# A change to a kernel

A Trainium2 kernel in Tile for eight cores. Each change is traced through the code before it is run; then its result is given, and at the end why.

## The inputs

From the reference program:

~~~python
D_MODEL = 2048
BATCH = 1
SEQ = 512
DEPTH = 2
HEAD_DIM_A = 128
N_HEADS_A = D_MODEL // (2 * HEAD_DIM_A)
WIDTH_A = N_HEADS_A * HEAD_DIM_A
CONV_K = 5
CHUNK = 64
WIDTH_B = D_MODEL // 2
S5_GROUP_CH = 16
N_GROUPS_B = WIDTH_B // S5_GROUP_CH
S5_STATE = 64
DT_MIN = 0.001
DT_MAX = 0.1
RMS_EPS = 1e-6
COL_QKV = 3 * WIDTH_A
COL_ZA = WIDTH_A
COL_BETA = 2 * N_HEADS_A
COL_ALPHA = 2 * N_HEADS_A
COL_U = WIDTH_B
COL_ZB = WIDTH_B
COL_GATES = 2 * D_MODEL
PROJ_WIDTH = COL_QKV + COL_ZA + COL_BETA + COL_ALPHA + COL_U + COL_ZB + COL_GATES
SPLIT_POINTS = list(np.cumsum([COL_QKV, COL_ZA, COL_BETA, COL_ALPHA, COL_U, COL_ZB]).tolist())
kernel_name = "hybrid_gdn_s5_bidir_encoder"
~~~

The reference program's inputs, by name, type and shape, before any split over the cores:

~~~text
x: bfloat16 [1, 512, 2048]
ln_g: bfloat16 [2, 2048]
w_in: bfloat16 [2, 2048, 10272]
conv_w: bfloat16 [2, 5, 3072]
a_log: bfloat16 [2, 2, 8]
dt_bias: bfloat16 [2, 2, 8]
head_norm_g: bfloat16 [2, 128]
lam_re: bfloat16 [2, 2, 64, 64]
lam_im: bfloat16 [2, 2, 64, 64]
log_dt: bfloat16 [2, 2, 64]
b_re: bfloat16 [2, 2, 64, 64, 16]
b_im: bfloat16 [2, 2, 64, 64, 16]
c_re: bfloat16 [2, 2, 64, 16, 64]
c_im: bfloat16 [2, 2, 64, 16, 64]
d_skip: bfloat16 [2, 1024]
w_glu: bfloat16 [2, 1024, 1024]
b_glu: bfloat16 [2, 1024]
w_pa: bfloat16 [2, 1024, 2048]
w_pb: bfloat16 [2, 1024, 2048]
b_gate: bfloat16 [2, 4096]
w_out: bfloat16 [2, 2048, 2048]
final_g: bfloat16 [2048]
~~~

## The kernel

This version passes the check below. Parts that the changes do not touch are left out, as marked.

~~~python
# ... lines 1 to 4 stand in the diff
import concourse.tile as tile
from concourse import mybir
BF = mybir.dt.bfloat16
F32 = mybir.dt.float32
ALU = mybir.AluOpType
AF = mybir.ActivationFunctionType
L = 512
D = 2048
EPS = 1e-6
GROUPS = [list(range(8))]
MAGIC = 12582912.0
# ... lines 16 to 20 left out
PAY = 1032
# ... lines 22 to 57 left out
def _const_sm():
# ... lines 59 to 62 left out
    for lv in range(7):
        b = 1 << lv
        low = ((i // (2 * b)) == (j // (2 * b))) & ((i // b) % 2 == 1) & ((j // b) % 2 == 0)
        cols.append(ident - low)
        cols.append(ident - low.T)
    return np.concatenate(cols, axis=1).astype(ml_dtypes.bfloat16)
def _const_f32():
    cols = [
        np.broadcast_to(np.arange(9)[None, :], (128, 9)),
        np.broadcast_to(np.arange(64)[None, :], (128, 64)),
# ... lines 73 to 84 stand in the diff
            for t in self.tasks:
                if any(n not in self.flags for n in t[3]):
                    continue
                r = max([t[2]] + [self.flags[n] for n in t[3]])
                late = max(0.0, r - self.pe - 0.05)
                if t[0] == 4 and self.dve - self.pe > 1.2:
                    late = max(late, self.dve - self.pe - 1.2)
                key = (late, t[0])
                if best is None or key < best[0]:
                    best = (key, t, r)
# ... lines 95 to 101 stand in the diff
            pe, dve, act, lat = (y.get(k, 0.0) for k in ("pe", "dve", "act", "lat"))
            end = r
            if pe:
                end = max(self.pe, r) + pe
                self.pe = end
            if dve:
                end = max(end + 0.1, self.dve) + dve
                self.dve = end
            if act:
                end = max(end + 0.1, self.act) + act
                self.act = end
            t[2] = end + (lat or 0.15)
            t[3] = tuple(y.get("need", ()))
            for s in y.get("set", ()):
                self.flags[s] = t[2]
def kernel(tc: tile.TileContext, ins: dict, outs: list) -> None:
    nc = tc.nc
    V, S, G, T = nc.vector, nc.scalar, nc.gpsimd, nc.tensor
# ... lines 120 to 122 left out
    with ExitStack() as st:
        wp = st.enter_context(tc.tile_pool(name="wp", bufs=1))
        cp = st.enter_context(tc.tile_pool(name="cp", bufs=1))
        ap_ = st.enter_context(tc.tile_pool(name="ap", bufs=1))
        sp = st.enter_context(tc.tile_pool(name="sp", bufs=2))
        pf = st.enter_context(tc.tile_pool(name="pf", bufs=2, space=bass.MemoryType.PSUM))
        pg = st.enter_context(tc.tile_pool(name="pg", bufs=4, space=bass.MemoryType.PSUM))
        p5 = st.enter_context(tc.tile_pool(name="p5", bufs=1, space=bass.MemoryType.PSUM))
        pp_ = st.enter_context(tc.tile_pool(name="pp", bufs=1, space=bass.MemoryType.PSUM))
        def bank(pool, name="bk"):
            return pool.tile([128, 512], F32, tag="b", name=name)
        def bankb(pool, name="bkb"):
            return pool.tile([128, 1024], BF, tag="b", name=name)
        def tt(eng, o, a, b, op):
            return eng.tensor_tensor(out=o, in0=a, in1=b, op=op)
        def ts(eng, o, a, s1, op0, s2=None, op1=None):
            if op1 is None:
                return eng.tensor_scalar(out=o, in0=a, scalar1=s1, scalar2=None, op0=op0)
# ... lines 141 to 151 stand in the diff
        S.dma_start(out=lnp[:], in_=ins["ln_g"].rearrange("l (j p) -> (l j) p", p=128))
        xin = ap_.tile([128, 4, 256], BF, name="xin", tag="w3")
        for h in range(2):
            nc.sync.dma_start(out=xin[:, 2 * h:2 * h + 2], in_=ins["x"][0, h * 256:(h + 1) * 256].rearrange("(c p) d -> p c d", p=128))
# ... lines 156 to 163 stand in the diff
        oneb = cb[:, 896:1024]
        W = {}
        def load(l, nm, gate=False):
            if nm == "ba":
                shape, src = [128, 16, 32], ins["w_in"][l].rearrange("(k p) n -> p k n", p=128)[:, :, 4096:4128]
            elif nm in WIN:
                off, width = WIN[nm]
                shape = [128, 16, width]
                src = ins["w_in"][l].rearrange("(k p) n -> p k n", p=128)[:, :, bass.ds(pid * width + off, width)]
            elif nm == "w_glu":
                shape, src = [128, 8, 128], ins[nm][l].rearrange("(k p) n -> p k n", p=128)
            elif nm in ("w_pa", "w_pb"):
                shape, src = [128, 8, 256], ins[nm][l].rearrange("(k p) n -> p k n", p=128)
            else:
                shape, src = [128, 16, 256], ins["w_out"][l].rearrange("(k p) n -> p k n", p=128)
            t = wp.tile(shape, BF, name=f"w_{nm}{l}", tag="w_" + WTAG.get(nm, nm))
            if gate:
                G.memset(t[0:1, 0, 0:2], 0.0)
            nc.sync.dma_start(out=t[:], in_=src)
            W[nm, l] = t
# ... lines 184 to 210 stand in the diff
        fgb = cp.tile([128, 256], BF, name="fgb")
        xT = cp.tile([128, 2, 512], F32, name="xT")
        lng_t = cp.tile([128, 4], F32, name="lng")
        ps = bankb(pp_)
        T.transpose(out=ps[:, 0:4], in_=lnp[:, :], identity=idb[0:4, 0:4])
        V.tensor_copy(out=lng_t[:], in_=ps[:, 0:4])
        lng5 = cp.tile([128, 4], F32, name="lng5")
        ts(V, lng5[:], lng_t[:], 0.5, ALU.mult)
        lng = lambda l, j: lng_t[:, 2 * l + j:2 * l + j + 1]
        ones1 = cp.tile([128, 1], BF, name="ones1")
        V.memset(ones1[:], 1.0)
# ... lines 222 to 228 stand in the diff
                self.mine = ap_.tile([128, PAY], BF, name="mine", tag="mine")
                self.sq = ap_.tile([128, 2, 512], BF, name="sq", tag="z")
                self.ev = [ap_.tile([128, 8, 512], BF, name=f"ev0_{l}", tag="ev0"), ap_.tile([128, 8, PAY - 512], BF, name=f"ev1_{l}", tag="ev1")]
            def send(self, j, cc):
                mine, ev = self.mine, self.ev
# ... lines 234 to 241 left out
                return cc.remote_dma_broadcast_einops(ev[j][:], mine[:, lo:hi], remote_sem=cc.sems[j], repeat="R p f -> S p R f")
        def gather(t, name, tag):
            e = ap_.tile([128, 8, 512], BF, name=name, tag=tag)
            with tc.collective(replica_groups=GROUPS, shared_outs=[e[:]], sems=1) as cc:
                i = cc.remote_dma_broadcast_einops(e[:], t[:], remote_sem=cc.sems[0], repeat="R p f -> S p R f")
# ... lines 247 to 249 left out
        with tc.collective(replica_groups=GROUPS, shared_outs=[e[:] for e in sx.ev], sems=2) as cc:
            iv = []
            for j in range(2):
                ps = bankb(pf)
                for c in range(4):
                    T.transpose(out=ps[:, c * 128:(c + 1) * 128], in_=xin[:, c, j * 128:(j + 1) * 128], identity=idb)
                ts(V, sx.mine[:, j * 512:(j + 1) * 512], ps[:, 0:512], lng(0, j), ALU.mult)
                act(sx.sq[:, j], ps[:, 0:512], AF.Square)
                iv.append(sx.send(j, cc))
# ... lines 259 to 267 stand in the diff
        )
        S.dma_start(out=colp[30:34, :], in_=ins["ln_g"].rearrange("l (j p) -> (l j) p", p=128))
        S.dma_start(out=colp[34:36, :], in_=ins["head_norm_g"][:, :])
        S.dma_start(out=colp[36:38, :], in_=ins["d_skip"][:, :])
        S.dma_start(out=colp[38:40, :], in_=ins["b_glu"][:, :])
        for r in range(4):
            S.dma_start(
# ... lines 275 to 295 stand in the diff
        hg5 = cp.tile([128, 2], F32, name="hg5")
        bgl5 = cp.tile([128, 2], F32, name="bgl5")
        bgt5 = cp.tile([128, 8], F32, name="bgt5")
# ... lines 299 to 314 stand in the diff
                tt(
                    G,
                    t[:, 5 * r:5 * r + 5],
                    idb.unsqueeze(1).to_broadcast([128, 5, 128]),
                    colv[:, l * 15 + 5 * r:l * 15 + 5 * r + 5].unsqueeze(2).to_broadcast([128, 5, 128]),
# ... lines 320 to 328 left out
        (wr, wi, n0, f0, sh, ch, em, nr, ni, den, t0, t1, fr, fi, f8) = [wk[:, i] for i in range(15)]
# ... lines 330 to 332 left out
        pQ = cp.tile([128, 2, 8, 16], BF, name="pQ")
        def reduce_turn(eng, dst, src, tmp):
            ts(eng, tmp, src, MAGIC, ALU.add)
# ... lines 336 to 350 stand in the diff
            dt_ = cp.tile([128, 16], F32, name="dt_")
            act(dt_[:], par[:, 2], AF.Exp)
# ... lines 353 to 355 left out
            ts(V, n0, wi, INV_2PI, ALU.mult, MAGIC, ALU.add)
            ts(V, n0, n0, MAGIC, ALU.subtract)
# ... lines 358 to 371 left out
            ts(V, an2[:], ang[:], 0.25, ALU.add)
            ts(V, ang[:], an2[:], MAGIC, ALU.add)
            ts(V, ang[:], ang[:], MAGIC, ALU.subtract)
            tt(V, an2[:], an2[:], ang[:], ALU.subtract)
# ... lines 376 to 382 stand in the diff
            tt(V, nr, em, pwr[:, 1], ALU.mult)
            tt(V, t0, sh, sh, ALU.mult)
            stt(nr, t0, -2.0, nr, ALU.mult, ALU.add)
            tt(V, ni, mag[:, 1], pwi[:, 1], ALU.mult)
            tt(V, den, lr, lr, ALU.mult)
            tt(V, t0, li, li, ALU.mult)
            tt(V, den, den, t0, ALU.add)
            V.reciprocal(out=den, in_=den)
            yield dict(dve=1.0)
            tt(V, t0, nr, lr, ALU.mult)
            tt(V, t1, ni, li, ALU.mult)
            tt(V, t0, t0, t1, ALU.add)
            tt(V, fr, t0, den, ALU.mult)
            tt(V, t0, ni, lr, ALU.mult)
            tt(V, t1, nr, li, ALU.mult)
            tt(V, t0, t0, t1, ALU.subtract)
# ... lines 399 to 411 stand in the diff
            tt(V, bt[:], brv, bc16(fi), ALU.mult)
            tt(V, Bb[:, 1], b0[:], bt[:], ALU.add)
            yield dict(dve=2.0)
            pc = bankb(pp_)
# ... lines 416 to 422 stand in the diff
                V.tensor_copy(out=pP[64:128, q], in_=pw[64:128, 1:9])
                V.tensor_copy(out=pQ[0:64, q], in_=pw[0:64, 0:8])
# ... lines 425 to 457 stand in the diff
                return a.unsqueeze(2).to_broadcast([128, 4, 8, 16])
            def xt(n):
                return ap_.tile([128, 4, 8, 16], BF, name=n, tag=("w3", "w4")[int(n[1])])[:]
            hl = lambda t, q, h: t[:, q, l * 8 + h * 4:l * 8 + h * 4 + 4]
            for q in range(2):
                Pn = ap_.tile([128, 8, 128], BF, name="Pn", tag="Zs")
                for h in range(2):
                    x0, x1 = xt("x0"), xt("x1")
# ... lines 466 to 468 left out
                    tt(V, Pv, x0, x1, ALU.subtract if q == 0 else ALU.add)
                    yield dict(dve=1.1)
                p_ = bankb(pp_)
                for g in range(8):
                    T.transpose(out=p_[:, g * 128:(g + 1) * 128], in_=Pn[:, g], identity=idb)
                S.copy(out=Pl[:, q].rearrange("p g a -> p (g a)"), in_=p_[:])
                yield dict(pe=0.6, act=0.9)
# ... lines 476 to 492 stand in the diff
                for q in range(2):
                    qv = Qt[:, q, hs].rearrange("p g s c -> p g (s c)")
# ... lines 495 to 511 left out
            for s in range(8):
                o = (7 - s) * 16
                nc.sync.dma_start(out=Ml[s * 16:(s + 1) * 16], in_=Kt[:, :, o:o + 128])
            yield dict(lat=3.0, set=[f"s5p{l}"])
        def layer_tasks(l, ev, sch):
            f = lambda *n: [x + str(l) for x in n]
# ... lines 518 to 531 stand in the diff
                for c in range(4):
# ... lines 533 to 539 stand in the diff
                R["rb"] = rb
                yield dict(pe=1.1, act=0.5, set=f("rb"))
# ... lines 542 to 545 left out
            vtk = ap_.tile([128, 4, 128], BF, name="vtk", tag="vtk")
# ... lines 547 to 588 left out
            def kchain():
                p_ = bank(pg)
                pj8(p_, W["k", l], 0, 0)
                yield dict(pe=2.1, need=f("ev1"))
                pj8(p_, W["k", l], 0, 1)
                if l == 0:
                    load(1, "k")
                yield dict(pe=2.1, need=f("rb"))
                pre = c_evac(p_, "k")
                yield dict(dve=0.6)
                s2, sqk = c_conv(pg, pre, "k")
                yield dict(pe=1.35, act=0.5, dve=0.6, lat=0.8)
                rk = c_norm(pg, sqk, "k")
                yield dict(pe=0.2, dve=0.1, lat=1.3)
                c_tok(pg, s2, rk, ktk)
                yield dict(pe=0.3, dve=0.6)
                c_back(pg, ktk, kT)
                yield dict(pe=0.3, act=0.5, set=f("k"))
            def gates():
                pba = bank(pg)
                pbv = pba[:, 0:128].rearrange("p (c n) -> p c n", c=4)
                for c in range(4):
# ... lines 611 to 618 stand in the diff
                tt(
                    V,
                    ba[:].rearrange("p q c -> p c q"),
                    pba[:, 0:128].rearrange("p (c q h) -> p c q h", c=4, h=8)[:, :, :, bass.ds(pid, 1)].rearrange("p c q o -> p c (q o)"),
                    R["rst"][:].unsqueeze(2).to_broadcast([128, 4, 4]),
# ... lines 624 to 626 left out
                act(be[:], ba[:, 0:2], AF.Tanh, scale=0.5)
                xa = sp.tile([128, 2, 4], F32, name="xa", tag="xa")
                ab = sp.tile([128, 2, 4], F32, name="ab", tag="ab")
                for d in range(2):
# ... lines 631 to 637 stand in the diff
                stt(xa[:], xa[:], 0.0, ab[:], ALU.max, ALU.add)
                gg_ = sp.tile([128, 2, 4], F32, name="gg", tag="gg")
                for d in range(2):
                    ts(V, gg_[:, d], xa[:, d], nea[:, 2 * l + d:2 * l + d + 1], ALU.mult)
# ... lines 642 to 658 left out
                b5 = sp.tile([128, 8], F32, name="b5", tag="b5")
# ... lines 660 to 671 left out
            VW = []
            T4 = lambda a: a.rearrange("p c t -> p (c t)")
            b4 = lambda a: a.unsqueeze(2).to_broadcast([128, 4, 128])
# ... lines 675 to 678 left out
            def lmat():
# ... lines 680 to 694 left out
                tiles["VW"] = big[:, :, :, 0:256]
# ... lines 696 to 718 left out
                for d in range(2):
                    p_ = bankb(pg)
                    for c in range(4):
                        T.transpose(out=p_[:, c * 128:(c + 1) * 128], in_=qk[:, d, c], identity=idb)
# ... lines 723 to 730 stand in the diff
                p_ = bankb(pg)
                for c in range(4):
                    T.transpose(out=p_[:, c * 128:(c + 1) * 128], in_=Lp[:, d, c], identity=idb)
                S.copy(out=T4(Mt[:, d]), in_=p_[:, 0:512])
# ... lines 735 to 755 left out
                for h in range(2):
                    p_ = bank(pg)
# ... lines 758 to 794 left out
            def outp():
# ... lines 796 to 822 left out
                R["eog"] = gather(og, f"eog{l}", "eog")
                yield dict(pe=0.3, dve=0.6, lat=4.8, need=f("mb"))
                mg = ap_.tile([128, 2, 512], BF, name="mg", tag="mine")
                emg = [ap_.tile([128, 8, 512], BF, name=f"em{j}_{l}", tag=f"ev{j}") for j in range(2)]
                iv = []
                with tc.collective(replica_groups=GROUPS, shared_outs=[emg[0][:], emg[1][:]], sems=2) as cc:
# ... lines 829 to 835 stand in the diff
                        iv.append(cc.remote_dma_broadcast_einops(emg[j][:], mg[:, j], remote_sem=cc.sems[j], repeat="R p f -> S p R f"))
                    for j in range(2):
                        cc.wait_inc(cc.sems[j], iv[j], acquire=[emg[j][:]])
                if l == 0:
                    load(1, "w_pa")
# ... lines 841 to 856 left out
                with tc.collective(replica_groups=GROUPS, shared_outs=[e[:] for e in nsx.ev], sems=2) as cc:
# ... lines 858 to 864 left out
                    for j in range(2):
                        cc.wait_inc(cc.sems[j], iv[j], acquire=[nsx.ev[j][:]])
# ... lines 867 to 869 left out
            def s5():
# ... lines 871 to 878 left out
                tt(V, uT[:], pu[:].rearrange("p (k s) -> p s k", s=8), R["rb"][:].rearrange("p (k s) -> p s k", s=8), ALU.mult)
                yield dict(dve=0.6)
                U = ap_.tile([128, 8, 64], BF, name="U", tag="U")
                pU = bank(p5)
                for g in range(8):
# ... lines 884 to 891 stand in the diff
                sa = ap_.tile([128, 2, 512], F32, name="sa", tag="w3")
                sb_ = ap_.tile([128, 2, 512], F32, name="sb_", tag="w4")
                for q in range(2):
                    pv = bank(p5)
                    for g in range(8):
                        gs = slice(g * 64, (g + 1) * 64)
# ... lines 898 to 916 left out
                yield dict(dve=1.2)
# ... lines 918 to 938 stand in the diff
                yT = bank(p5)
                for t in range(8):
                    for g in range(8):
                        T.matmul(out=yT[:, t * 64:(t + 1) * 64], lhsT=Zsel[:, t, 112 - 16 * g:240 - 16 * g], rhs=Yc[:, g, :], start=(g == 0), stop=(g == 7))
                yt = ap_.tile([128, 512], F32, name="yt", tag="e1")
                stt(yt[:], uT[:].rearrange("p s k -> p (s k)"), colv[:, 36 + l:37 + l], yT[:], ALU.mult, ALU.add)
                ys = ap_.tile([128, 512], BF, name="ys", tag="ys")
                act(ys[:].rearrange("p (k s) -> p s k", s=8), yt[:].rearrange("p (s k) -> p s k", s=8), AF.Gelu_apprx_tanh)
                eys = gather(ys, f"eys{l}", "eys")
# ... lines 948 to 954 stand in the diff
                act(tg[:], pl_[:], AF.Tanh, bias=bgl5[:, l:l + 1], scale=0.5)
                pzy = ap_.tile([128, 512], BF, name="pzy", tag="uT")
                stt(pzy[:], R["pzzb"][:], 0.25, ys[:], ALU.mult, ALU.mult)
                yg = ap_.tile([128, 512], BF, name="yg", tag="Yc")
                stt(yg[:], tg[:], 1.0, pzy[:], ALU.add, ALU.mult)
                eyg = gather(yg, f"eyg{l}", "eys")
                yield dict(pe=2.1, act=0.6, dve=0.6, lat=4.5, need=f("fill"))
# ... lines 962 to 968 stand in the diff
                    if j == 1 and l == 0:
                        load(1, "w_pb")
                    yield dict(pe=2.1, dve=0.6, set=f("mb") if j else ())
            def fill():
                pre = {}
                for nm in ("q", "v"):
                    p_ = bank(pf)
                    pj8(p_, W[nm, l], 0, 0)
                    yield dict(pe=2.1, need=f("ev1"))
                    pj8(p_, W[nm, l], 0, 1)
                    if l == 0:
# ... lines 980 to 986 stand in the diff
                yield dict(pe=1.35, act=0.5, dve=0.6)
# ... lines 988 to 991 left out
                c_tok(pf, s2v, None, vtk)
                yield dict(pe=0.3, act=0.5, set=f("v"), lat=1.0)
# ... lines 994 to 1000 stand in the diff
                        pj4(p_, W[nm, l], 0, j)
                        yield dict(pe=1.05, lat=0.01)
                    if l == 0:
                        load(1, nm)
                    z = ap_.tile([128, 512], F32, name="z", tag="z")
                    tt(V, z[:], p_[:], R["rb"][:], ALU.mult)
                    th = ap_.tile([128, 512], BF, name="thz", tag="thz")
                    act(th[:], z[:], AF.Tanh, scale=0.5)
# ... lines 1009 to 1015 stand in the diff
                        for jk in range(4):
                            pj4(p_, W[nm, l], j * 128, jk)
                            yield dict(pe=1.05, lat=0.01)
                        z = ap_.tile([128, 512], F32, name="zg", tag="z")
                        tt(V, z[:], p_[:], R["rb"][:], ALU.mult)
                        o = ap_.tile([128, 512], BF, name=f"gt{a}{j}", tag=f"gt{a}{j}")
                        bi_ = (l * 2 + a) * 2 + j
                        act(o[:], z[:], AF.Tanh, bias=bgt5[:, bi_:bi_ + 1], scale=0.5)
# ... lines 1024 to 1060 stand in the diff
        sch.flags["ev01"] = sch.flags["x0"] - 1.5
        sch.flags["ev11"] = sch.flags["x0"]
        R1 = layer_tasks(1, R0["next"], sch)
        sch.run()
        import sys; print("MODEL", sorted((round(v,1),k) for k,v in sch.flags.items()), sch.pe, sch.dve, sch.act, file=sys.stderr)
        emg = R1["emg"]
        fin = ap_.tile([128, 4, 260], BF, name="fin", tag="mine")
        scr = ap_.tile([128, 256], F32, name="scr", tag="z")
        ssf = ap_.tile([128, 4], F32, name="ssf")
        V.memset(fin[:, :, 258:260], 0.0)
        px = []
        for c in range(4):
            cs = slice(c * 128, (c + 1) * 128)
            px.append(bank(pg))
# ... lines 1075 to 1080 left out
        efi = [ap_.tile([128, 8, 2, 260], BF, name=f"efi{h}", tag=("eys", "eog")[h]) for h in range(2)]
        iv = []
        with tc.collective(replica_groups=GROUPS, shared_outs=[e[:] for e in efi], sems=2) as cc:
            for c in range(4):
# ... lines 1085 to 1091 left out
                if c % 2 == 1:
                    h = c // 2
                    iv.append(cc.remote_dma_broadcast_einops(efi[h][:], fin[:, 2 * h:2 * h + 2], remote_sem=cc.sems[h], repeat="R p a f -> S p R a f"))
# ... lines 1095 to 1102 left out
            ob = ap_.tile([128, 2048], BF, name=f"ob{c}", tag=("w3", "w4", "ev0", "ev1")[c])
# ... lines 1104 to 1107 left out
~~~

## The check

Each version is built for the chip and then run in the instruction-level simulator with its race detector on. The run must end, and the outputs must be finite and agree with the reference within bounds. A version can fail by a data race, a semaphore race, a deadlock, NaN or inf, wrong values, a read of memory that it has not written, or a refusal by the build. The simulator fills memory that was never written with NaN and refuses most reads of bytes that still belong to an earlier tile. Tile gives a tile its slot at its first write; tiles of one tag take their slots in the order in which the code first writes them, while other ready work may be reordered; a deadlock over slots is found when the kernel is built.

## Change 1, to the kernel above

~~~diff
--- before.py
+++ after.py
@@ -1,4 +1,5 @@
 import math
+from contextlib import nullcontext
 import ml_dtypes
 import numpy as np
 import concourse.bass as bass
@@ -73,12 +74,13 @@
     ]
     return np.concatenate([np.asarray(c, np.float32) for c in cols], axis=1)
 class Sched:
-    def __init__(self):
+    def __init__(self, tc):
+        self.tc = tc
         self.pe = self.dve = self.act = 0.0
         self.flags = {}
         self.tasks = []
-    def add(self, prio, gen, ready=0.0, need=()):
-        self.tasks.append([prio, gen, ready, need])
+    def add(self, prio, gen, ready=0.0, need=(), lift=None):
+        self.tasks.append([prio, gen, ready, need, lift])
     def run(self, until=None):
         while self.tasks and (until is None or until not in self.flags):
             best = None
@@ -95,7 +97,8 @@
             assert best is not None, [(t[0], [n for n in t[3] if n not in self.flags]) for t in self.tasks]
             _, t, r = best
             try:
-                y = next(t[1])
+                with self.tc.high_priority(offset=t[4]) if t[4] else nullcontext():
+                    y = next(t[1])
             except StopIteration:
                 self.tasks.remove(t)
                 continue
@@ -141,11 +144,26 @@
             return eng.tensor_scalar(out=o, in0=a, scalar1=s1, scalar2=s2, op0=op0, op1=op1)
         def stt(o, a, s, b, op0, op1):
             return V.scalar_tensor_tensor(out=o, in0=a, scalar=s, in1=b, op0=op0, op1=op1)
+        def pin(ins, on=True):
+            if on:
+                tc.keep_in_program_order(ins)
+            return ins
         def act(o, i, f, bias=0.0, scale=1.0):
             return S.activation(out=o, in_=i, func=f, bias=bias, scale=scale)
         cb_d = nc.inline_tensor(_const_bf16(), name="cbf")
         sm_d = nc.inline_tensor(_const_sm(), name="csm")
         cf_d = nc.inline_tensor(_const_f32(), name="cff")
+        bri = cp.tile([128, 2, 2, 8, 16], BF, name="bri")
+        for q, nm in enumerate(("b_re", "b_im")):
+            for l in range(2):
+                for d in range(2):
+                    G.dma_start(out=bri[d * 64:(d + 1) * 64, q, l], in_=ins[nm][l, d].rearrange("g p c -> p g c"))
+        cin = cp.tile([128, 2, 2, 128], BF, name="cin")
+        for q, nm in enumerate(("c_re", "c_im")):
+            G.dma_start(
+                out=cin[:, q].rearrange("a l (d p) -> a (l d) p", d=2),
+                in_=ins[nm].rearrange("l d g c p -> (g c) (l d) p"),
+            )
         cb = cp.tile([128, 1024], BF, name="cb")
         S.dma_start(out=cb[:, 0:128], in_=cb_d[:, 0:128])
         lnp = cp.tile([4, 128], BF, name="lnp")
@@ -156,8 +174,16 @@
         warm = sp.tile([1, 4], F32, name="warm", tag="warm")
         V.memset(warm[:], 0.0)
         act(warm[:, 1:2], warm[:, 0:1], AF.Tanh)
-        nc.sync.dma_start(out=cb[:, 128:1024], in_=cb_d[:, 128:1024])
-        adt = cp.tile([1, 8], BF, name="adt")
+        raw = cp.tile([8, 3, 2, 2, 64], BF, name="raw")
+        nc.sync.dma_start(out=raw[:, 0].rearrange("g l d p -> g (l d) p"), in_=ins["lam_re"].rearrange("l d g p -> g (l d) p"))
+        nc.sync.dma_start(out=raw[:, 1].rearrange("g l d p -> g (l d) p"), in_=ins["lam_im"].rearrange("l d g p -> g (l d) p"))
+        ldt = cp.tile([8, 4], BF, name="ldt")
+        nc.sync.dma_start(out=ldt[:], in_=ins["log_dt"].rearrange("l d g -> g (l d)"))
+        cfs = cp.tile([128, 73], F32, name="cfs")
+        nc.sync.dma_start(out=cfs[:], in_=cf_d[:, :])
+        kvec = cfs[:, 0:9]
+        jvec = cfs[:, 9:73]
+        adt = cp.tile([128, 8], BF, name="adt")
         idb = cb[:, 0:128]
         NEG = cb[:, 640:896].rearrange("p (d j) -> p d j", d=2)
         strict = cb[:, 384:640].rearrange("p (d j) -> p d j", d=2)
@@ -184,27 +210,7 @@
         WIN = {"u": (4128, 128), "k": (1024, 128), "q": (0, 128), "v": (2048, 128), "zb": (5152, 128), "za": (3072, 128), "ga": (6176, 256), "gb": (8224, 256)}
         WTAG = {"w_out": "ga"}
         load(0, "k")
-        load(0, "ba")
-        raw = cp.tile([8, 3, 2, 2, 64], BF, name="raw")
-        nc.sync.dma_start(out=raw[:, 0].rearrange("g l d p -> g (l d) p"), in_=ins["lam_re"].rearrange("l d g p -> g (l d) p"))
-        nc.sync.dma_start(out=raw[:, 1].rearrange("g l d p -> g (l d) p"), in_=ins["lam_im"].rearrange("l d g p -> g (l d) p"))
-        ldt = cp.tile([8, 4], BF, name="ldt")
-        nc.sync.dma_start(out=ldt[:], in_=ins["log_dt"].rearrange("l d g -> g (l d)"))
-        cfs = cp.tile([128, 73], F32, name="cfs")
-        nc.sync.dma_start(out=cfs[:], in_=cf_d[:, :])
-        kvec = cfs[:, 0:9]
-        jvec = cfs[:, 9:73]
-        bri = cp.tile([128, 2, 2, 8, 16], BF, name="bri")
-        for q, nm in enumerate(("b_re", "b_im")):
-            for l in range(2):
-                for d in range(2):
-                    nc.sync.dma_start(out=bri[d * 64:(d + 1) * 64, q, l], in_=ins[nm][l, d].rearrange("g p c -> p g c"))
-        cin = cp.tile([128, 2, 2, 128], BF, name="cin")
-        for q, nm in enumerate(("c_re", "c_im")):
-            nc.sync.dma_start(
-                out=cin[:, q].rearrange("a l (d p) -> a (l d) p", d=2),
-                in_=ins[nm].rearrange("l d g c p -> (g c) (l d) p"),
-            )
+        nc.sync.dma_start(out=cb[:, 128:1024], in_=cb_d[:, 128:1024])
         colp = cp.tile([48, 128], BF, name="colp")
         smt = cp.tile([128, 14 * 128], BF, name="smt")
         SM = smt[:].rearrange("p (v d j) -> p v d j", v=7, d=2)
@@ -222,7 +228,7 @@
         mhalf = cp.tile([128, 4], F32, name="mhalf")
         V.memset(mhalf[:], -0.5)
         idf = cp.tile([128, 128], F32, name="idf")
-        V.tensor_copy(out=idf[:], in_=idb)
+        G.tensor_copy(out=idf[:], in_=idb)
         class SendX:
             def __init__(self, l):
                 self.l = l
@@ -259,9 +265,6 @@
                 V.tensor_copy(out=xT[:, j], in_=ps[:, 0:512])
             for j in range(2):
                 cc.wait_inc(cc.sems[j], iv[j], acquire=[sx.ev[j][:]])
-        load(0, "u", True)
-        for nm in ("q", "v"):
-            load(0, nm)
         S.dma_start(
             out=colp[0:30, :],
             in_=ins["conv_w"].rearrange("l i (j h d) -> (l i j) h d", j=3, h=8)[:, bass.ds(pid, 1), :].rearrange("r o d -> r (o d)"),
@@ -275,21 +278,25 @@
                 out=colp[40 + 2 * r:42 + 2 * r, :],
                 in_=ins["b_gate"][r // 2].rearrange("(a h j p) -> a h j p", a=2, h=8, j=2)[r % 2][bass.ds(pid, 1)].rearrange("o j p -> (o j) p"),
             )
-        S.dma_start(out=adt[:, 0:4], in_=ins["a_log"].rearrange("l d o -> o (l d)"))
-        S.dma_start(out=adt[:, 4:8], in_=ins["dt_bias"].rearrange("l d o -> o (l d)"))
+        S.dma_start(out=adt[:, 0:4], in_=ins["a_log"].rearrange("l d o -> (l d o)").partition_broadcast(128))
+        S.dma_start(out=adt[:, 4:8], in_=ins["dt_bias"].rearrange("l d o -> (l d o)").partition_broadcast(128))
         S.dma_start(out=fgb[:], in_=ins["final_g"][:].partition_broadcast(128))
+        load(0, "ba", True)
+        load(0, "u")
+        load(0, "q")
+        load(0, "v")
         nc.sync.dma_start(out=smt[:], in_=sm_d[:, :])
-        for nm in ("zb", "za", "w_glu", "gb", "ga", "w_pb", "w_pa"):
+        for nm in ("zb", "za", "w_glu", "ga", "gb", "w_pb", "w_pa"):
             load(0, nm)
         tri = cp.tile([128, 2, 128], F32, name="tri")
-        V.tensor_copy(out=tri[:].rearrange("p d j -> p (d j)"), in_=cb[:, 128:384])
+        G.tensor_copy(out=tri[:].rearrange("p d j -> p (d j)"), in_=cb[:, 128:384])
         onef = cp.tile([128, 128], F32, name="onef")
-        V.memset(onef[:], 1.0)
+        G.memset(onef[:], 1.0)
         id2f = cp.tile([128, 128], F32, name="id2f")
-        ts(V, id2f[:], idf[:], 2.0, ALU.mult)
+        ts(G, id2f[:], idf[:], 2.0, ALU.mult)
         Zsel = cp.tile([128, 8, 240], BF, name="Zsel")
         G.memset(Zsel[:].bitcast(mybir.dt.uint32), 0)
-        V.tensor_copy(out=Zsel[:, :, 112:128], in_=idb.rearrange("p (g c) -> p g c", g=8))
+        G.tensor_copy(out=Zsel[:, :, 112:128], in_=idb.rearrange("p (g c) -> p g c", g=8))
         colv = cp.tile([128, 48], F32, name="colv")
         adb = cp.tile([128, 8], F32, name="adb")
         nea = cp.tile([128, 4], F32, name="nea")
@@ -299,16 +306,14 @@
         CD = {}
         def small_params():
             ps = bankb(pp_)
-            T.transpose(out=ps[:, 0:48], in_=colp[:, :], identity=idb[0:48, 0:48])
-            V.tensor_copy(out=colv[:], in_=ps[:, 0:48])
-            pb = bank(pp_)
-            T.matmul(out=pb[:, 0:8], lhsT=oneb[0:1, :], rhs=adt[:], start=True, stop=True)
-            V.tensor_copy(out=adb[:], in_=pb[:, 0:8])
+            pin(T.transpose(out=ps[:, 0:48], in_=colp[:, :], identity=idb[0:48, 0:48]))
+            pin(S.copy(out=colv[:], in_=ps[:, 0:48]))
+            G.tensor_copy(out=adb[:], in_=adt[:])
             act(nea[:], adb[:, 0:4], AF.Exp)
-            ts(V, nea[:], nea[:], -1.0, ALU.mult)
-            ts(V, hg5[:], colv[:, 34:36], 0.5, ALU.mult)
-            ts(V, bgl5[:], colv[:, 38:40], 0.5, ALU.mult)
-            ts(V, bgt5[:], colv[:, 40:48], 0.5, ALU.mult)
+            ts(G, nea[:], nea[:], -1.0, ALU.mult)
+            ts(G, hg5[:], colv[:, 34:36], 0.5, ALU.mult)
+            ts(G, bgl5[:], colv[:, 38:40], 0.5, ALU.mult)
+            ts(G, bgt5[:], colv[:, 40:48], 0.5, ALU.mult)
         def conv_diag(l):
             t = cp.tile([128, 15, 128], BF, name="cdg", tag="cdg")
             for r in range(3):
@@ -336,15 +341,15 @@
             ts(eng, tmp, tmp, MAGIC, ALU.subtract)
             tt(eng, dst, src, tmp, ALU.subtract)
         def s5_shared():
-            V.tensor_copy(
+            pin(V.tensor_copy(
                 out=raw[:, 2].rearrange("g l d p -> g (l d) p"),
                 in_=ldt[:].unsqueeze(2).to_broadcast([8, 4, 64]),
-            )
+            ))
             pp = bankb(pp_)
             for q in range(3):
                 for l in range(2):
                     o = (q * 2 + l) * 8
-                    T.transpose(out=pp[:, o:o + 8], in_=raw[:, q, l].rearrange("g d p -> g (d p)"), identity=idb[0:8, 0:8])
+                    pin(T.transpose(out=pp[:, o:o + 8], in_=raw[:, q, l].rearrange("g d p -> g (d p)"), identity=idb[0:8, 0:8]))
             par = cp.tile([128, 3, 16], F32, name="par")
             V.tensor_copy(out=par[:].rearrange("p a b -> p (a b)"), in_=pp[:, 0:48])
             lr, li = par[:, 0], par[:, 1]
@@ -376,7 +381,7 @@
             act(pwr[:], an2[:], AF.Sin, scale=TWO_PI_SAFE)
             ts(V, f8, f0, 8.0, ALU.mult)
             reduce_turn(V, f8, f8, n0)
-            yield dict(dve=1.6, act=2.0)
+            yield dict(dve=1.6, act=2.0, set=["shared"])
             ts(V, t0, em, -1.0, ALU.mult, 1.0, ALU.add)
             V.reciprocal(out=t0, in_=t0)
             stt(em, em, 2.0, t0, ALU.mult, ALU.mult)
@@ -399,13 +404,13 @@
             tt(V, fi, t0, den, ALU.mult)
             tt(V, pwr[:], pwr[:], mag[:], ALU.mult)
             tt(V, pwi[:], pwi[:], mag[:], ALU.mult)
-            yield dict(dve=1.0)
+            yield dict(dve=1.0, need=["bri"])
             b0 = ap_.tile([128, 16, 16], F32, name="b0", tag="w3")
             bt = ap_.tile([128, 16, 16], F32, name="bt", tag="w4")
             bc16 = lambda a: a.unsqueeze(2).to_broadcast([128, 16, 16])
             brv = bri[:, 0].rearrange("p l g c -> p (l g) c")
             biv = bri[:, 1].rearrange("p l g c -> p (l g) c")
-            tt(V, b0[:], brv, bc16(fr), ALU.mult)
+            pin(tt(V, b0[:], brv, bc16(fr), ALU.mult))
             tt(V, bt[:], biv, bc16(fi), ALU.mult)
             tt(V, Bb[:, 0], b0[:], bt[:], ALU.subtract)
             tt(V, b0[:], biv, bc16(fr), ALU.mult)
@@ -416,7 +421,7 @@
             for q in range(2):
                 for l in range(2):
                     o = (q * 2 + l) * 128
-                    T.transpose(out=pc[:, o:o + 128], in_=cin[:, q, l], identity=idb)
+                    pin(T.transpose(out=pc[:, o:o + 128], in_=cin[:, q, l], identity=idb))
             V.tensor_copy(out=CT[:].rearrange("p q l a -> p (q l a)"), in_=pc[:, 0:512])
             for q, pw in enumerate((pwr, pwi)):
                 V.tensor_copy(out=pP[0:64, q], in_=pw[0:64, 8:0:-1])
@@ -425,33 +430,36 @@
                 V.tensor_copy(out=pQ[64:128, q], in_=pw[64:128, 7::-1])
             yield dict(pe=0.3, dve=1.6)
         S5P = {}
+        RT = {}
         Qpad = cp.tile([128, 2, 4, 240], BF, name="Qpad")
         G.memset(Qpad[:].bitcast(mybir.dt.uint32), 0)
-        def s5_params(l):
+        def s5_rot(l):
             lg = slice(l * 8, l * 8 + 8)
-            Qt = cp.tile([128, 2, 8, 8, 16], BF, name="Qt", tag="Qt")
-            Pl = cp.tile([128, 2, 8, 128], BF, name="Pl", tag="Pl")
-            Ml = cp.tile([128, 8, 128], BF, name="Ml", tag="Ml")
             cosT = cp.tile([128, 8, 64], F32, name="cosT", tag="cosT")
             sinT = cp.tile([128, 8, 64], F32, name="sinT", tag="sinT")
             dec = cp.tile([128, 8, 64], F32, name="dec", tag="dec")
-            S5P[l] = (Pl, Qt, Ml, cosT, sinT, dec)
+            RT[l] = (cosT, sinT, dec)
             jb = jvec.unsqueeze(1).to_broadcast([128, 8, 64])
-            tmpJ = ap_.tile([128, 8, 64], F32, name="tmpJ", tag="w3")[:]
-            tt(G, sinT[:], f8[:, lg].unsqueeze(2).to_broadcast([128, 8, 64]), jb, ALU.mult)
-            ts(G, tmpJ, sinT[:], MAGIC, ALU.add, MAGIC, ALU.subtract)
-            yield dict(lat=2.0)
-            tt(G, sinT[:], sinT[:], tmpJ, ALU.subtract)
-            ts(G, cosT[:], sinT[:], 0.25, ALU.add)
-            yield dict(lat=2.0)
-            ts(G, tmpJ, cosT[:], MAGIC, ALU.add, MAGIC, ALU.subtract)
-            tt(G, cosT[:], cosT[:], tmpJ, ALU.subtract)
-            yield dict(lat=2.0)
+            tmpJ = ap_.tile([128, 8, 64], F32, name="tmpJ", tag="e1")[:]
+            tt(V, sinT[:], f8[:, lg].unsqueeze(2).to_broadcast([128, 8, 64]), jb, ALU.mult)
+            ts(V, tmpJ, sinT[:], MAGIC, ALU.add, MAGIC, ALU.subtract)
+            yield dict(dve=1.2)
+            tt(V, sinT[:], sinT[:], tmpJ, ALU.subtract)
+            ts(V, cosT[:], sinT[:], 0.25, ALU.add)
+            yield dict(dve=1.2)
+            ts(V, tmpJ, cosT[:], MAGIC, ALU.add, MAGIC, ALU.subtract)
+            tt(V, cosT[:], cosT[:], tmpJ, ALU.subtract)
+            yield dict(dve=1.2)
             act(sinT[:], sinT[:], AF.Sin, scale=TWO_PI_SAFE)
             act(cosT[:], cosT[:], AF.Sin, scale=TWO_PI_SAFE)
             G.tensor_copy(out=dec[:], in_=mag[:, 8, lg].unsqueeze(2).to_broadcast([128, 8, 64]))
             G.memset(dec[:, :, 0:1], 0.0)
-            yield dict(act=2.5)
+            yield dict(act=2.5, set=[f"rot{l}"])
+        def s5_params(l):
+            Qt = cp.tile([128, 2, 8, 8, 16], BF, name="Qt", tag="Qt")
+            Pl = cp.tile([128, 2, 8, 128], BF, name="Pl", tag="Pl")
+            Ml = cp.tile([128, 8, 128], BF, name="Ml", tag="Ml")
+            S5P[l] = (Pl, Qt, Ml)
             def pwb(t, q, h):
                 return t[:, q, :, l * 8 + h * 4:l * 8 + h * 4 + 4].rearrange("p s g -> p g s").unsqueeze(3).to_broadcast([128, 4, 8, 16])
             def vb(a):
@@ -476,17 +484,16 @@
             for h in range(2):
                 Cre = CT[:, 0, l].rearrange("p (g c) -> p g c", g=8)[:, h * 4:h * 4 + 4]
                 Cim = CT[:, 1, l].rearrange("p (g c) -> p g c", g=8)[:, h * 4:h * 4 + 4]
-                x0, x1 = xt("x0"), xt("x1")
-                tt(V, x0, pwb(pQ, 0, h), vb(Cre), ALU.mult)
-                tt(V, x1, pwb(pQ, 1, h), vb(Cim), ALU.mult)
-                tt(V, Qt[:, 0, h * 4:h * 4 + 4], x0, x1, ALU.subtract)
-                yield dict(dve=1.8)
-                x0, x1 = xt("x0"), xt("x1")
-                tt(V, x0, pwb(pQ, 0, h), vb(Cim), ALU.mult)
-                tt(V, x1, pwb(pQ, 1, h), vb(Cre), ALU.mult)
-                fl = lambda t: t.rearrange("p g s c -> p (g s c)")
-                stt(fl(Qt[:, 1, h * 4:h * 4 + 4]), fl(x0), -1.0, fl(x1), ALU.mult, ALU.subtract)
-                yield dict(dve=1.8)
+                for q in range(2):
+                    x0, x1 = xt("x0"), xt("x1")
+                    tt(V, x0, pwb(pQ, 0, h), vb((Cre, Cim)[q]), ALU.mult)
+                    tt(V, x1, pwb(pQ, 1, h), vb((Cim, Cre)[q]), ALU.mult)
+                    if q == 0:
+                        tt(V, Qt[:, 0, h * 4:h * 4 + 4], x0, x1, ALU.subtract)
+                    else:
+                        fl = lambda t: t.rearrange("p g s c -> p (g s c)")
+                        stt(fl(Qt[:, 1, h * 4:h * 4 + 4]), fl(x0), -1.0, fl(x1), ALU.mult, ALU.subtract)
+                    yield dict(dve=1.1)
             Kt = ap_.tile([16, 8, 240], BF, name="Kt", tag="w4")
             for h in range(2):
                 hs = slice(h * 4, h * 4 + 4)
@@ -518,14 +525,14 @@
             R = {}
             def pj8(p_, w, m0, j):
                 for r in range(8):
-                    T.matmul(out=p_[:], lhsT=w[:, 2 * r + j, m0:m0 + 128], rhs=ev[j][:, r, 0:512], start=(j == 0 and r == 0), stop=(j == 1 and r == 7))
+                    pin(T.matmul(out=p_[:], lhsT=w[:, 2 * r + j, m0:m0 + 128], rhs=ev[j][:, r, 0:512], start=(j == 0 and r == 0), stop=(j == 1 and r == 7)), r == 0)
             def pj4(p_, w, m0, i):
                 j = i // 2
                 for r in range(4 * (i % 2), 4 * (i % 2) + 4):
                     T.matmul(out=p_[:], lhsT=w[:, 2 * r + j, m0:m0 + 128], rhs=ev[j][:, r, 0:512], start=(j == 0 and r == 0), stop=(j == 1 and r == 7))
             def head():
                 rst = sp.tile([128, 4], F32, name="rst", tag="rst")
-                V.tensor_reduce(out=rst[:], in_=ev[1][:, :, 512:520].rearrange("p r (h c) -> p c r h", h=2), axis=mybir.AxisListType.XY, op=ALU.add)
+                pin(V.tensor_reduce(out=rst[:], in_=ev[1][:, :, 512:520].rearrange("p r (h c) -> p c r h", h=2), axis=mybir.AxisListType.XY, op=ALU.add))
                 ts(V, rst[:], rst[:], 1.0 / D, ALU.mult, EPS, ALU.add)
                 tt(G, rst[:], rst[:], mhalf[:], ALU.pow)
                 dg = ap_.tile([128, 4, 128], F32, name="dg", tag="dg")
@@ -533,7 +540,7 @@
                     ts(V, dg[:, c], idf[:], rst[:, c:c + 1], ALU.mult)
                 R["rst"] = rst
                 yield dict(dve=1.2, lat=1.4)
-                pr = bank(pp_)
+                pr = bank(pg)
                 T.matmul(out=pr[:], lhsT=onef[:], rhs=dg[:].rearrange("p c t -> p (c t)"), start=True, stop=True)
                 rb = ap_.tile([128, 512], F32, name="rb", tag="rb")
                 S.copy(out=rb[:], in_=pr[:])
@@ -611,8 +618,9 @@
                     n = 0
                     for j in range(2):
                         for r in range(8):
-                            T.matmul(out=pbv[:, c], lhsT=ev[j][:, r, c * 128:(c + 1) * 128], rhs=W["ba", l][:, 2 * r + j, :], start=(n == 0), stop=(n == 15))
+                            pin(T.matmul(out=pbv[:, c], lhsT=ev[j][:, r, c * 128:(c + 1) * 128], rhs=W["ba", l][:, 2 * r + j, :], start=(n == 0), stop=(n == 15)), n == 0 and c == 0)
                             n += 1
+                yield dict(pe=3.4, need=f("rb"))
                 if l == 0:
                     load(1, "ba")
                 ba = sp.tile([128, 4, 4], F32, name="ba", tag="ba")
@@ -631,7 +639,7 @@
                     ts(V, xa[:, d], ba[:, 2 + d], adb[:, 4 + 2 * l + d:5 + 2 * l + d], ALU.add)
                 stt(ab[:], xa[:], -1.0, xa[:], ALU.mult, ALU.max)
                 act(ab[:], ab[:], AF.Exp, scale=-1.0)
-                yield dict(pe=3.4, dve=0.4, act=0.2, lat=0.3)
+                yield dict(dve=0.4, act=0.2, lat=0.3)
                 ts(V, be[:], be[:], 1.0, ALU.add, 0.5, ALU.mult)
                 act(ab[:], ab[:], AF.Ln, bias=1.0)
                 yield dict(act=1.5)
@@ -723,8 +731,8 @@
                     S.copy(out=T4(qkT[:, d]), in_=p_[:, 0:512])
                     yield dict(pe=0.3, act=0.5, set=f("qk") if d else (), need=f("v") if d else ())
                 for d in range(2):
-                    tt(V, R["VW"][:, d, :, 0:128], vtk[:], b4(R["b5"][:, 4 * d:4 * d + 4]), ALU.mult)
-                yield dict(dve=1.2, set=f("VW"))
+                    tt(G, R["VW"][:, d, :, 0:128], vtk[:], b4(R["b5"][:, 4 * d:4 * d + 4]), ALU.mult)
+                yield dict(lat=2.5, set=f("VW"))
             def delta(d):
                 Mt, Tb, Ub, Rb, Kd, UW, qd, VW = (R[x] for x in ("Mt", "Tb", "Ub", "Rb", "Kd", "UW", "qd", "VW"))
                 eg = R["eg"]
@@ -829,7 +837,7 @@
                     for j in range(2):
                         pa = bank(pg)
                         for r in range(8):
-                            T.matmul(out=pa[:], lhsT=W["w_pa", l][:, r, j * 128:(j + 1) * 128], rhs=R["eog"][:, r, :], start=(r == 0), stop=(r == 7))
+                            pin(T.matmul(out=pa[:], lhsT=W["w_pa", l][:, r, j * 128:(j + 1) * 128], rhs=R["eog"][:, r, :], start=(r == 0), stop=(r == 7)), r == 0)
                         ma = ap_.tile([128, 512], F32, name="ma", tag="z")
                         stt(ma[:], R["gt", "ga", j][:], 1.0, pa[:], ALU.add, ALU.mult)
                         tt(V, mg[:, j], ma[:], R["mb", j][:], ALU.add)
@@ -884,8 +892,9 @@
                     for s in range(8):
                         T.matmul(out=pU[:, g * 64:(g + 1) * 64], lhsT=Zsel[:, g, 112 - 16 * s:240 - 16 * s], rhs=uT[:, s, :], start=(s == 0), stop=(s == 7))
                 S.copy(out=U[:].rearrange("p g k -> p (g k)"), in_=pU[:])
-                yield dict(pe=2.4, act=0.5, need=f("s5p"))
-                Pl, Qt, Ml, cosT, sinT, dec = S5P[l]
+                yield dict(pe=2.4, act=0.5, need=f("s5p", "rot"))
+                Pl, Qt, Ml = S5P[l]
+                cosT, sinT, dec = RT[l]
                 ct = cosT[:].rearrange("p g j -> p (g j)")
                 sn = sinT[:].rearrange("p g j -> p (g j)")
                 dc = dec[:].rearrange("p g j -> p (g j)")
@@ -918,21 +927,21 @@
                 tt(V, sb_[:, 1], Yi, sn, ALU.mult)
                 tt(V, sa[:, 1], Yr, sn, ALU.mult)
                 Zs = ap_.tile([128, 2, 8, 64], BF, name="Zs", tag="Zs")
-                G.memset(Zs[0:64, :, :, 0:1], 0.0)
-                G.memset(Zs[64:128, :, :, 63:64], 0.0)
+                G.memset(Zs[:, :, :, 0:1], 0.0)
                 yield dict(dve=1.2)
                 for q, (src, src1, op) in enumerate(((sa, sb_, ALU.subtract), (sb_, sa, ALU.add))):
                     a3 = src[:, 0].rearrange("p (g j) -> p g j", g=8)
                     b3 = src1[:, 1].rearrange("p (g j) -> p g j", g=8)
-                    tt(V, Zs[0:64, q, :, 1:64], a3[0:64, :, 0:63], b3[0:64, :, 0:63], op)
-                    tt(V, Zs[64:128, q, :, 0:63], a3[64:128, :, 62::-1], b3[64:128, :, 62::-1], op)
-                    yield dict(dve=1.2)
+                    tt(V, Zs[:, q, :, 1:64], a3[:, :, 0:63], b3[:, :, 0:63], op)
+                yield dict(dve=1.2)
                 py_ = bank(p5)
                 for g in range(8):
                     gs = slice(g * 64, (g + 1) * 64)
                     T.matmul(out=py_[:, gs], lhsT=Ml[:, g], rhs=U[:, g, :], start=True, stop=False)
                     for q in range(2):
-                        T.matmul(out=py_[:, gs], lhsT=Qt[:, q, g].rearrange("p s c -> p (s c)"), rhs=Zs[:, q, g, :], start=False, stop=(q == 1))
+                        qt = Qt[:, q, g].rearrange("p s c -> p (s c)")
+                        T.matmul(out=py_[:, gs], lhsT=qt[0:64], rhs=Zs[0:64, q, g, :], start=False, stop=False)
+                        T.matmul(out=py_[:, gs], lhsT=qt[64:128], rhs=Zs[64:128, q, g, ::-1], start=False, stop=(q == 1))
                 Yc = ap_.tile([128, 8, 64], BF, name="Yc", tag="Yc")
                 S.copy(out=Yc[:].rearrange("p g k -> p (g k)"), in_=py_[:])
                 yield dict(pe=1.3, act=0.5, set=f("s5scan"))
@@ -948,7 +957,7 @@
                 yield dict(pe=2.4, dve=0.6, act=1.9, lat=4.5, need=f("zb"))
                 pl_ = bank(p5)
                 for r in range(8):
-                    T.matmul(out=pl_[:], lhsT=W["w_glu", l][:, r, :], rhs=eys[:, r, :], start=(r == 0), stop=(r == 7))
+                    pin(T.matmul(out=pl_[:], lhsT=W["w_glu", l][:, r, :], rhs=eys[:, r, :], start=(r == 0), stop=(r == 7)), r == 0)
                 if l == 0:
                     load(1, "w_glu")
                 tg = ap_.tile([128, 512], BF, name="tg", tag="U")
@@ -962,7 +971,7 @@
                 for j in range(2):
                     pb_ = bank(pf)
                     for r in range(8):
-                        T.matmul(out=pb_[:], lhsT=W["w_pb", l][:, r, j * 128:(j + 1) * 128], rhs=eyg[:, r, :], start=(r == 0), stop=(r == 7))
+                        pin(T.matmul(out=pb_[:], lhsT=W["w_pb", l][:, r, j * 128:(j + 1) * 128], rhs=eyg[:, r, :], start=(r == 0), stop=(r == 7)), r == 0)
                     mb = ap_.tile([128, 512], F32, name="mb", tag=f"e{1 + j}")
                     stt(mb[:], R["gt", "gb", j][:], 1.0, pb_[:], ALU.add, ALU.mult)
                     R["mb", j] = mb
@@ -980,7 +989,7 @@
                         load(1, nm)
                     yield dict(pe=2.1, need=f("rb"))
                     pre[nm] = c_evac(p_, nm)
-                    yield dict(dve=0.6)
+                    yield dict(dve=0.6, need=f("wv") if nm == "q" else ())
                 s2q, sqq = c_conv(pf, pre["q"], "q")
                 yield dict(pe=1.35, act=0.5, dve=0.6)
                 s2v, _ = c_conv(pf, pre["v"], "v")
@@ -994,7 +1003,7 @@
                 c_tok(pf, s2q, rk, qtk)
                 yield dict(pe=0.3, dve=0.6)
                 c_back(pf, qtk, qT)
-                yield dict(pe=0.3, act=0.5, set=f("q"))
+                yield dict(pe=0.3, act=0.5, set=f("q"), need=f("wzb"))
                 for nm in ("zb", "za"):
                     p_ = bank(pf)
                     for j in range(4):
@@ -1009,7 +1018,7 @@
                     o = ap_.tile([128, 512], BF, name="pz" + nm, tag="pz" + nm)
                     stt(o[:], th[:], 1.0, z[:], ALU.add, ALU.mult)
                     R["pz" + nm] = o
-                    yield dict(lat=0.01, set=f(nm))
+                    yield dict(lat=0.01, set=f(nm), need=f("wza" if nm == "zb" else "wga"))
                 for a, nm in ((0, "ga"), (1, "gb")):
                     for j in range(2):
                         p_ = bank(pf)
@@ -1024,37 +1033,44 @@
                         R["gt", nm, j] = o
                     if nm == "ga":
                         load(l, "w_out")
+                        yield dict(lat=0.01, need=f("wgb"))
                     elif l == 0:
                         load(1, "gb")
                 yield dict(lat=0.01, set=f("fill"))
             def delta_task(d):
                 return delta(d)
             t0 = max(sch.pe, sch.flags.get(f"ev0{l}", 0.0))
-            sch.add(0, head(), t0, f("ev1"))
-            sch.add(0.7, kchain(), t0, f("ev0"))
-            sch.add(0.5, gates(), t0, f("rb"))
+            sch.add(0, head(), t0, f("ev1"), 200)
+            sch.add(0.7, kchain(), t0, f("ev0"), 100)
+            sch.add(0.5, gates(), t0, f("ev1", "wba"), 100)
             sch.add(1, lmat(), t0, f("k", "D"))
             for d in range(2):
                 sch.add(2, delta(d), t0, f("L"))
             sch.add(0, outp(), t0, f("st0", "st1"))
-            sch.add(1, s5(), t0, f("ev0"))
-            sch.add(3, fill(), t0, f("ev0"))
+            sch.add(1, s5(), t0, f("ev0", "wu"), 300)
+            sch.add(3, fill(), t0, f("ev0", "wq"), -200)
             return R
         def params_task():
             small_params()
+            yield dict(pe=0.3, act=0.2)
             conv_diag(0)
-            yield dict(pe=0.3, dve=1.0)
+            yield dict(lat=3.6)
         def s5_tasks_0():
             yield from s5_shared()
             yield from s5_params(0)
-        sch = Sched()
-        sch.flags["ev00"] = 19.2
-        sch.flags["ev10"] = 22.2
+        def s5_rot_1():
+            yield from s5_rot(1)
+        sch = Sched(tc)
+        sch.flags.update(ev00=20.6, wba0=24.6, wu0=28.0, bri=20.0, cin=20.0, wq0=30.5, wv0=33.5, wzb0=38, wza0=41, wga0=46.0, wgb0=49.2)
+        sch.flags.update({n: 0.0 for n in ("wba1", "wu1", "wq1", "wv1", "wzb1", "wza1", "wga1", "wgb1")})
+        sch.flags["ev10"] = 23.6
         sch.pe = sch.dve = sch.act = 15.0
-        sch.add(-1, params_task(), 24.3)
-        sch.add(0.6, s5_tasks_0(), 21.3)
+        sch.add(0.1, params_task(), 27.5)
+        sch.add(0.6, s5_tasks_0(), 15.0, (), 200)
+        sch.add(0.65, s5_rot(0), 15.0, ("shared",))
         R0 = layer_tasks(0, sx.ev, sch)
         sch.add(4, s5_params(1), 0.0, ("mb0", "s5p0"))
+        sch.add(4, s5_rot(1), 0.0, ("s5scan0", "mb0"))
         sch.run(until="x0")
         for t in sch.tasks:
             t[0] = 0.6
~~~

### Trace

1. Hunks in order.
 - `Sched` gains `tc` and `lift`; each `next(t[1])` of a task with a `lift` runs under `high_priority(offset=t[4])`. `pin` calls `tc.keep_in_program_order`.
 - `bri`, `cin` move to GpSimd DMAs. `raw`, `ldt`, `cfs` move earlier and `cb[:, 128:1024]` later. `adt` becomes [128, 8].
 - `idf`, `tri`, `onef`, `id2f`, `Zsel` writes go to GpSimd. Loads are reordered and the gate moves from `u` to `ba`.
 - `small_params` drops its matmul. `s5_shared` gains the flag `shared` and the need `bri`.
 - `s5_rot` splits off `s5_params`; `tmpJ` moves from tag `w3` to `e1`. The Q loop is folded.
 - `head` takes `pr` from `pg`. `gates` is split by a yield. The `VW` product goes to GpSimd.
 - `s5` writes `Zs` without reversal and splits each K=128 matmul into partitions 0:64 and 64:128.
 - New flags, priorities and lifts are added.

2. Scheduler fields: `t[3]` stays `need` and `t[4]` is `lift`. The new needs are wba, wu, wq, wv, wzb, wza, wga and wgb, with suffix 0 or 1. `sch.flags.update` sets all sixteen, and `bri` too. `shared` and `rot{l}` are set by yields. No flag lacks a setter. How the builder treats a negative offset is not printed.

3. Constant moves. Does anything read `cb[:, 128:1024]` before its moved DMA? `NEG`, `strict` and `oneb` are views; the first printed data read is the `tri` copy, after the DMA. `bri` and `cin` are written before `s5_shared` reads them. The GpSimd copies `idf`, `tri`, `id2f` and `Zsel` read and write SBUF only, which GpSimd may do.

4. `adt`: the old destination [1, 4] from `l d o -> o (l d)` gives o=1 and l·d=4. The new `(l d o)` therefore has 4 elements, and the broadcast fills [128, 4] twice. `adb` is [128, 8], so the copy fits and gives the values the ones-row matmul spread.

5. Is `adb` traced as written before `gates` reads it, and `conv_diag(0)` before `c_conv`? Model: `kchain` takes PE 20.6 to 22.7, then 23.6 to 25.7; `gates` takes 25.7 to 29.1. `head` has priority 0 and takes PE to 30.2, which sets `rb0` near 30.9. `params_task` (ready 27.5, priority 0.1) comes next and is ready again near 31.2. The second part of `gates` needs `rb0`, so it follows `small_params`. `kchain` needs `rb0` and then an evacuation of 0.6, so its convolution is ready near 31.8 at the earliest and follows `conv_diag`. Order holds on this estimate.

6. PSUM pool `pg`, four slots: `kchain` holds one bank while waiting for `rb`, `pba` a second, `pr` a third. `pr` is read by `S.copy` in the same step. Three of four leave no cycle. In `pp_`, one slot, each tile is filled and evacuated within one generator step.

7. Tag `e1`, one slot, on the printed lines: `tmpJ` for layer 0, `yt`, `mb` j=0, `tmpJ` for layer 1, `yt` and `mb` j=0 for layer 1. `s5_rot(1)` needs `mb0`, which is set after `mb` is written but before `outp` reads it in `tt(V, mg[:, j], ma[:], R["mb", j][:], ALU.add)`. Can `tmpJ` block that read? The write of `tmpJ` is unpinned and waits for the slot; the printed `outp` lines use `z`, `mine`, `ev0`, `ev1`, `eog` and weights, none from `s5_rot(1)`. Other ready work may pass the waiting write, so no cycle is shown. `cosT`, `sinT` and `dec` of layer 1 are written after `s5scan0`, past their layer-0 reads.

8. Rotation values: `f8` is finished before `set=["shared"]`, and the lines after that yield do not write `f8` or `mag`. The fused add and subtract of MAGIC on VectorE must round between the operations; the Trainium skill, on the VectorE page, gives a chain of full fp32 ALUs, so it rounds. The angle reduction stands.

9. Q loop: for q=0, x0 = pQ0·Cre, x1 = pQ1·Cim, subtract. For q=1, x0 = pQ0·Cim, x1 = pQ1·Cre, −x0−x1. Identical to the removed lines. `VW` on GpSimd multiplies `vtk` by `b5`, a tile from `sp`, both in SBUF; the allocation of `big` is left out, but its use with `vtk` gives no sign of PSUM.

10. `Zs` indices. Old upper half: column k held a3[62−k] for k=0..62, and column 63 was 0. New: column 0 is 0 and column k holds a3[k−1]. Reading `Zs[64:128, q, g, ::-1]` gives at k the column 63−k: k=0 gives a3[62], k=30 gives a3[32], k=63 gives 0. The same. The memset covers column 0 and the two `tt` cover 1:64 on all partitions, so nothing is unwritten.

11. Accumulation into `py_`: `Ml` with start=True, then four matmuls with start=False; only the last has stop=True. Columns g·64 to g·64+63 of one 2 KiB bank: g=0 is 0:64, g=4 is 256:320, g=7 is 448:512. The bits are right if the writes are ordered.

12. Are those writes ordered? The changed lines are:
 `T.matmul(out=py_[:, gs], lhsT=qt[0:64], rhs=Zs[0:64, q, g, :], ...)`
 `T.matmul(out=py_[:, gs], lhsT=qt[64:128], rhs=Zs[64:128, q, g, ::-1], ...)`
 Both have K=64 and M=128. By the Trainium skill's TensorE page the row tile follows the operands' start partition, here 0 and 64. These are two different row tiles whose matmuls run concurrently, and both write all four quadrants of the same bank at the same 64 columns.

13. Could program order on TensorE cover this? The TensorE page says matmuls start and end in program order, but that is a stagger of a few nanoseconds, not exclusion. The Trainium skill's PSUM page says different row tiles may not access one bank at the same time, that software must synchronise them, and that two such writes of one tiling mode into one bank × quadrant raise the collision. Tile gives two TensorE instructions queue order only, and its bank safety excepts exactly different row tiles; a PSUM tile of its own for each row tile is one cure. Here both use `py_`, and no wait stands between them.

14. Frequency: for g=0, q=0 the sequence is row 0, row 64; for q=1 again row 0, row 64; then the full-height `Ml` of g=1. That gives 16 such pairs per layer, plus the row-64 to row-0 transition inside each g. The removed full K=128 matmul had no such pair. The pair is adjacent in program order with the same operand tiles ready, so it does not depend on a rare schedule.

15. Remaining places: `pl_`, `pb_` and `pa` only gain `pin`, with full K. Reversed reads of a moving operand are a plain step of −1 along the partition. The gate memset on `ba`, `t[0:1, 0, 0:2]`, fits [128, 16, 32].

16. Weighing: flags, slots, moved constants and the reversal algebra close on the printed lines. The one fault is in `s5`: row tiles 0 and 64 accumulate into one bank of `py_` with nothing but queue order. It is present on every schedule, first in the layer-0 scan. The expected failure is a PSUM bank conflict; what remains doubtful is whether the check models row-tile concurrency, and if it does not, the sums come out right and the version passes.

Verdict before the run: it fails with a data race (chance of passing: 39 in 100).

### Result

The version failed with a data race.

~~~text
concourse.bass_interp.WorkerRaceCondition: Worker process crashed during simulation: 1 (exit code 1), 2 (exit code 1), 3 (exit code 1), 4 (exit code 1), 5 (exit code 1), 6 (exit code 1), 7 (exit code 1), 8 (exit code 1)
Worker 1 raised bass_rust.PsumBankConflict: PSUM bank conflict (core 0): PE WRITE(bk_1253) and the earlier PE WRITE(bk_1253) both use PSUM bank 6, partitions 0-31, and nothing orders them: the earlier instruction is PE instruction #996 and engine PE is only synchronized with PE instructions through #906. PSUM collision: two Tensor Engine matmuls from different row tiles (stationary operands at SBUF partitions 0 and 64, tiling mode 64x128) write the same PSUM bank quadrant (partitions 0-127 and 0-127) without ordering. The PE array runs different row tiles of one tiling mode concurrently; on tr [cut]
Prior Instruction I-1255 :  PE Matmult wait:S[DVE_88]>=177 out=[dt.float32@bk_1253_set:[[512, 128], [1, 64]]] in=[dt.bfloat16@Zs_1225_set:[[1024, 64], [1, 64]], dt.bfloat16@Qt_503_set:[[2048, 64], [1, 128]]] start_tensor_calc=False stop_tensor_calc=False tile_size=(64, 128) tile_position=(0, 0) ldweights=False  layer=timed_kernel
Current Instruction I-1256 :  PE Matmult out=[dt.float32@bk_1253_set:[[512, 128], [1, 64]]] in=[dt.bfloat16@Zs_1225_set+65599:[[1024, 64], [-1, 64]], dt.bfloat16@Qt_503_set+131072:[[2048, 64], [1, 128]]] start_tensor_calc=False stop_tensor_calc=False tile_size=(64, 128) tile_position=(64, 0) ldweights=False  layer=timed_kernel
Prior Instruction Traceback:
File "kernel.py", line 1074, in kernel
sch.run(until="x0")
File "kernel.py", line 101, in run
y = next(t[1])
File "kernel.py", line 943, in s5
T.matmul(out=py_[:, gs], lhsT=qt[0:64], rhs=Zs[0:64, q, g, :], start=False, stop=False)
Current Instruction Traceb
~~~

## Trying a fix

Steps 12 to 14 found this fault: I-1255 (`qt[0:64]`, tile position (0, 0)) and I-1256 (`qt[64:128]`, position (64, 0)) both write `bk_1253`, bank 6, unordered. One full-height matmul removes both row tiles, but its upper `Zs` half must be stored reversed.

~~~diff
--- before.py
+++ after.py
@@ -928,10 +928,12 @@
                 tt(V, sa[:, 1], Yr, sn, ALU.mult)
                 Zs = ap_.tile([128, 2, 8, 64], BF, name="Zs", tag="Zs")
-                G.memset(Zs[:, :, :, 0:1], 0.0)
+                G.memset(Zs[0:64, :, :, 0:1], 0.0)
+                G.memset(Zs[64:128, :, :, 63:64], 0.0)
                 yield dict(dve=1.2)
                 for q, (src, src1, op) in enumerate(((sa, sb_, ALU.subtract), (sb_, sa, ALU.add))):
                     a3 = src[:, 0].rearrange("p (g j) -> p g j", g=8)
                     b3 = src1[:, 1].rearrange("p (g j) -> p g j", g=8)
-                    tt(V, Zs[:, q, :, 1:64], a3[:, :, 0:63], b3[:, :, 0:63], op)
+                    tt(V, Zs[0:64, q, :, 1:64], a3[0:64, :, 0:63], b3[0:64, :, 0:63], op)
+                    tt(V, Zs[64:128, q, :, 0:63], a3[64:128, :, 62::-1], b3[64:128, :, 62::-1], op)
                 yield dict(dve=1.2)
                 py_ = bank(p5)
@@ -940,7 +942,5 @@
                     T.matmul(out=py_[:, gs], lhsT=Ml[:, g], rhs=U[:, g, :], start=True, stop=False)
                     for q in range(2):
-                        qt = Qt[:, q, g].rearrange("p s c -> p (s c)")
-                        T.matmul(out=py_[:, gs], lhsT=qt[0:64], rhs=Zs[0:64, q, g, :], start=False, stop=False)
-                        T.matmul(out=py_[:, gs], lhsT=qt[64:128], rhs=Zs[64:128, q, g, ::-1], start=False, stop=(q == 1))
+                        T.matmul(out=py_[:, gs], lhsT=Qt[:, q, g].rearrange("p s c -> p (s c)"), rhs=Zs[:, q, g, :], start=False, stop=(q == 1))
                 Yc = ap_.tile([128, 8, 64], BF, name="Yc", tag="Yc")
                 S.copy(out=Yc[:].rearrange("p g k -> p (g k)"), in_=py_[:])
~~~

All three matmuls per group now use 128 rows, so no two row tiles meet in `py_`. In the upper half columns 0 to 62 take 62 down to 0 and column 63 is zeroed; the lower half mirrors this, so all 64 columns are written. No tile or PSUM bank is added, and the yields stay as changed. The remaining risk is a fault later in layer 0 or in layer 1 that the first stop hid. Chance of passing: 84 in 100.

The patched version passed the check.

The run confirms that the full-height `Qt` matmuls remove the conflict and that nothing behind it fails the check; the patched version was not run on a chip. The patch cures the fault, adds no wait, and keeps the merged yield. It gives up the unreversed `Zs`: two memsets instead of one and four `tt` writes instead of two. The other hunks passed together, none tested alone.

## Why change 1 failed

The deciding rule stands in the Trainium skill's PSUM page: different row tiles of one tiling mode may not write one bank quadrant at once, and software must keep them apart. TensorE queue order does not.

Before the change each `Qt` matmul read all 128 partitions of `Qt` and `Zs`, so no second row tile existed in this accumulation.

On a chip. A collision is expected there too: the PSUM page measured error 1004 for such writes at four or more fp32 columns per matmul, and these write 64. This kernel on a chip: not run.

The trace in hindsight. The verdict was right. Steps 12 and 13 decided it and hold. Recounted, step 14's 8 groups times 2 values of q give 16 pairs per layer. Step 1 is too wide where it says that each K=128 matmul in `s5` is split: only the `Qt` matmuls are, and the `Ml` matmul keeps its full height, as step 14 says. The result settles step 16's doubt: the check does model row-tile concurrency. Step 5 rested on estimated model times, step 2 left the negative `lift` unseen, and step 9 inferred the memory of `big` from left-out lines; the patched version keeps those lines and passes, which supports all three, and step 7 on tag `e1` likewise.

To carry over. When a K=128 matmul is split by partition halves whose outputs lie in one PSUM bank quadrant, at the same columns or not, check the start partitions of the operands: starts at 0 and 64 are different row tiles, and program order on TensorE does not keep their writes there apart. For example, order the writes by a wait or an explicit drain, give each row tile its own PSUM tile, or keep the matmul at full height as here.
